# A change to a kernel

A Trainium2 kernel in raw Bass. Each change is traced through the code before it is run; then its result is given, and at the end why.

## The inputs

From the reference program:

~~~python
D_MODEL = 1024
BATCH = 1
SEQ = 1024
DEPTH = 1
DEC_BATCH = 1
DEC_SEQ = 32
PAST_LEN = 512
CHUNK = 64
N_META = 16
D_RG = 1024
N_RG_HEADS = 16
RG_HEAD_DIM = D_RG // N_RG_HEADS
RG_CONV = 4
RG_C = 8.0
D_CV = 1024
CV_CONV = 31
D_MIX = D_RG + D_CV
D_IN = 2 * D_RG + 3 * D_CV
EPS = 1e-6
kernel_name = 'hymba_rglru_conformer_stream_step'
_drawn_inputs = setup_inputs
def setup_inputs(seed: int = 0) -> dict:
    key = jax.random.key(seed)
    ks = jax.random.split(key, 24)
    f32 = jnp.float32
    nrm = lambda k, s, sc: jax.random.normal(k, s, f32) * sc
    u = jax.random.uniform(ks[12], (DEPTH, D_RG), f32, 0.9, 0.999)
    a0 = u ** (1.0 / RG_C)
    lam = jnp.log(a0) - jnp.log1p(-a0)
    return {
        'x_prompt': nrm(ks[0], (BATCH, SEQ, D_MODEL), 1.0),
        'x_sample': nrm(ks[1], (DEC_BATCH, DEC_SEQ, D_MODEL), 1.0),
        'state_rg_h': nrm(ks[2], (DEPTH, DEC_BATCH, D_RG), 0.5),
        'state_rg_conv': nrm(ks[3], (DEPTH, DEC_BATCH, RG_CONV - 1, D_RG), 1.0),
        'state_cv_conv': nrm(ks[4], (DEPTH, DEC_BATCH, CV_CONV - 1, D_CV), 0.5),
        'meta_tokens': nrm(ks[5], (N_META, D_MODEL), 1.0),
        'pre_norm_g': 1.0 + nrm(ks[6], (DEPTH, D_MODEL), 0.02),
        'w_in': nrm(ks[7], (DEPTH, D_MODEL, D_IN), D_MODEL ** -0.5),
        'rg_conv_w': nrm(ks[8], (DEPTH, RG_CONV, D_RG), RG_CONV ** -0.5),
        'rg_conv_b': nrm(ks[9], (DEPTH, D_RG), 0.02),
        'rg_wa': nrm(ks[10], (DEPTH, N_RG_HEADS, RG_HEAD_DIM, RG_HEAD_DIM), RG_HEAD_DIM ** -0.5),
        'rg_ba': nrm(ks[11], (DEPTH, D_RG), 0.02),
        'rg_wx': nrm(ks[13], (DEPTH, N_RG_HEADS, RG_HEAD_DIM, RG_HEAD_DIM), RG_HEAD_DIM ** -0.5),
        'rg_bx': nrm(ks[14], (DEPTH, D_RG), 0.02),
        'rg_lambda': lam,
        'cv_conv_w': nrm(ks[15], (DEPTH, CV_CONV, D_CV), CV_CONV ** -0.5),
        'cv_conv_b': nrm(ks[16], (DEPTH, D_CV), 0.02),
        'cv_ln_g': 1.0 + nrm(ks[17], (DEPTH, D_CV), 0.02),
        'cv_ln_b': nrm(ks[18], (DEPTH, D_CV), 0.02),
        'cv_w_pw2': nrm(ks[19], (DEPTH, D_CV, D_CV), D_CV ** -0.5),
        'cv_b_pw2': nrm(ks[20], (DEPTH, D_CV), 0.02),
        'w_out': nrm(ks[21], (DEPTH, D_MIX, D_MODEL), D_MIX ** -0.5),
        'post_norm_g': 1.0 + nrm(ks[22], (DEPTH, D_MODEL), 0.02),
    }
def setup_inputs(seed=0):
    import zlib
    import numpy as np
    out = dict(_drawn_inputs(seed))
    spreads = {}
    factors = {'rg_ba': 8.0,
     'rg_bx': 8.0,
     'cv_conv_b': 2.737,
     'cv_ln_g': 4.788,
     'cv_ln_b': 5.623,
     'cv_b_pw2': 3.459,
     'post_norm_g': 3.99}
    for name, (base, spread) in spreads.items():
        noise = np.random.default_rng([zlib.crc32(name.encode()), seed]).standard_normal(out[name].shape)
        drawn = base * np.exp(spread * noise) if base else spread * noise
        out[name] = __import__('jax').numpy.asarray(drawn.astype(out[name].dtype))
    for name, factor in factors.items():
        out[name] = (out[name] * factor).astype(out[name].dtype)
    return out
~~~

## The kernel

This version passes the check below. Parts that the changes do not touch are left out, as marked.

~~~python
from contextlib import ExitStack
import numpy as np
import concourse.bass as bass
from concourse import mybir
from concourse.alu_op_type import AluOpType as ALU
F32 = mybir.dt.float32
F32R = mybir.dt.float32r
ACT = mybir.ActivationFunctionType
P = 128
D = 1024
KT = D // P
META, SEQ, DEC = 16, 1024, 32
T = META + SEQ + DEC
TO = SEQ + DEC
EPS = 1e-6
XCH = [(0, 358), (358, 358), (716, 356)]
OCH = 352
assert sum(n for _, n in XCH) == T and 3 * OCH == TO
# ... lines 19 to 22 left out
R_CH = R_LEN // 3
# ... lines 24 to 28 left out
V_SAMPLE_IN = CPAD + META + SEQ + CPAD
V_IN = V_SAMPLE_IN + DEC
C_LEN = SEQ + CPAD + DEC
C_SAMPLE = SEQ + CPAD
C_CH = C_LEN // 3
assert 3 * C_CH == C_LEN and META + C_LEN + CPAD == V_IN
P_CW, P_RW, P_RB, P_BA, P_BX, P_LAM, P_CB, P_LG, P_LB, P_B2, P_PG, P_H0, P_RS, P_CS = (
    0, 31, 35, 36, 37, 38, 39, 40, 41, 42, 43, 44, 45, 48)
PAR = P_CS + CPAD
Q_CW, Q_BA, Q_BX, Q_SP, Q_NSP = PAR, PAR + CW, PAR + CW + 1, PAR + CW + 2, PAR + CW + 3
PARQ = Q_NSP + 1
O_HP, O_HS, O_RP, O_RS, O_CP, O_CS = 0, 1, 2, 5, 8, 38
NOUT = O_CS + CPAD
# ... lines 42 to 49 left out
X_BANK = [0, 2, 6]
LAST_BANK = {"x": [0, 1, 2], "gc": [3, 4, 0], "gr": [0, 7, 3]}
LAST_GATE2_BANK = (3, 4)
MEAN_BANK, VAR_BANK = 1, 4
PW_BANK = [4, 0]
# ... lines 55 to 57 left out
LATE_PW, LATE_OUT = 0, KT
SQ_TILES = [0, 1, 2, 3, 4, 6]
SQ_SLOT = {0: 0, 1: 1, 2: 2, 3: 3, 4: 0, 6: 1, 7: 2}
HI_ACT, HI_DVE = [0, 1, 2, 4, 5, 7], [3, 6]
LO_POOL, LO_DVE = [1, 4, 6], [0, 2, 3, 5, 7]
DER_STEPS = 22
# ... lines 64 to 70 stand in the diff
          y_prompt, y_sample, rg_h_p, rg_c_p, cv_c_p, rg_h_s, rg_c_s, cv_c_s):
    top = [(nc.sbuf_base + 31) // 32 * 32]
    def take(nbytes):
        at = top[0]
        top[0] = at + (nbytes + 31) // 32 * 32
        assert top[0] <= nc.sbuf_usable_end, (top[0], nc.sbuf_usable_end)
        return at
    def at(name, shape, dt, offset):
        return nc.alloc_sbuf_tensor_at(name, [P] + shape, dt, offset=offset)
    def new(name, shape, dt=F32):
        return at(name, shape, dt, take(4 * int(np.prod(shape))))
    act_hi_at = top[0]
    act_hi = new("act_hi", [KT, T], F32R)
    act_lo = new("act_lo", [KT, T], F32R)
    conv_at = take(4 * KT * C_LEN)
    conv_out = at("conv_out", [KT, C_LEN], F32, conv_at)
    yc_lo = at("yc_lo", [KT, C_LEN], F32R, conv_at)
    wstage_at = take(2 * 4 * D)
    wstage = at("wstage", [2, KT, P], F32, wstage_at)
    w_hi = new("w_hi", [2, KT, P], F32R)
    w_lo = new("w_lo", [2, KT, P], F32R)
    w2_at = take(2 * 4 * D)
    w2_hi = at("w2_hi", [KT, P], F32R, w2_at)
    w2_lo = at("w2_lo", [KT, P], F32R, w2_at + 4 * D)
    par = new("par", [KT, PARQ])
    ident = new("ident", [P])
    mean_w = new("mean_w", [P])
    eps_col = new("eps_col", [1])
    WHI = [w_hi[:, 0], w_hi[:, 1], w2_hi[:, :, :]]
    WLO = [w_lo[:, 0], w_lo[:, 1], w2_lo[:, :, :]]
# ... lines 101 to 136 left out
    tanh_g = put("tanh_g", [T])
    cv_in = put("cv_in", [2, V_IN])
    csum = put("csum", [C_LEN])
    assert 4 * D <= 4 * R_LEN
    par_rows = at("par_rows", [D], F32, arena)
    put2, spot = phase(cv_bufs)
    sqs = put2("sqs", [4, C_LEN])
    sq5 = at("sq5", [C_LEN], F32, w2_at)
    rstd_at = spot[0]
    rstd_b = put2("rstd_b", [C_LEN])
    silu_l = at("silu_l", [2, TO], F32, cv_bufs)
    state_rows = at("state_rows", [D], F32, rstd_at)
    assert arena + 4 * KT * TO <= cv_bufs
    yr = at("yr", [KT, TO], F32, arena)
    yr_lo = at("yr_lo", [KT, TO], F32R, arena)
    put3, _ = phase(arena + 4 * KT * TO)
    o_tok = put3("o_tok", [9, D])
    rs_o = put3("rs_o", [2, 9])
    put4, spot = phase(w2_at)
    o_c = put4("o_c", [2, YCH[0][1]])
# ... lines 157 to 164 stand in the diff
    yr_spill = nc.dram_tensor("yr_spill", [KT, P, TO], F32, kind="Internal").ap()
    ctx = ExitStack()
    with ctx:
        def sem(name):
            return ctx.enter_context(nc.semaphore(name))
        x_loaded = [sem(f"x_loaded{i}") for i in range(4)]
# ... lines 171 to 190 left out
        late_los = sem("late_los")
# ... lines 192 to 251 left out
        oproj = sem("oproj")
        half_done = sem("half_done")
        o_copied = sem("o_copied")
        o_sq = sem("o_sq")
        o_ssq = sem("o_ssq")
        ss_done = sem("ss_done")
        o_turned = sem("o_turned")
# ... lines 259 to 266 stand in the diff
        w_pw_v = cv_w_pw2.rearrange("d (k p) e -> p (d k) e", p=P)
        w_out_v = w_out.rearrange("d (h k p) e -> p (d h k) e", h=2, p=P)
        xp_v = x_prompt.rearrange("b t d -> (b t) d")
        xs_v = x_sample.rearrange("b t d -> (b t) d")
        first = P - META
        x_tiles = [[(0, meta_tokens, 0, META), (META, xp_v, 0, first)]]
        for t in range(1, 8):
            x_tiles.append([(0, xp_v, first + (t - 1) * P, P)])
        x_tiles.append([(0, xp_v, SEQ - META, META), (META, xs_v, 0, DEC)])
        x_rows = [P] * 8 + [META + DEC]
        NX = len(x_tiles)
        x_dmas = [len(t) for t in x_tiles]
# ... lines 279 to 286 stand in the diff
                   (P_RS, state_rg_conv[0, 0]), (P_CS, state_cv_conv[0, 0])]
        def hi_done(engine, k):
            if k in HI_DVE:
                engine.wait_ge(v_hi_dve, 2 * HI_DVE.index(k) + 2)
            else:
                engine.wait_ge(v_hi, 2 * HI_ACT.index(k) + 2)
        block = ctx.enter_context(nc.Block())
        @block.sync
        def _(sp):
            def load_x(t):
                for row, src, r0, n in x_tiles[t]:
                    if t >= 4:
                        sp.wait_ge(x_normed, t - 3)
                    sp.dma_start(x_in[row:row + n, t % 4, :], src[r0:r0 + n, :]).then_inc(x_loaded[t % 4], 16)
            def load_w(slot, src):
                sp.dma_start(wstage[:, slot], src).then_inc(w_loaded[slot], 16)
            def w_in_cols(s, c):
                return w_in_v[:, :, bass.ds(c * P + COLUMN[s] * D, P)]
# ... lines 305 to 307 left out
            sp.dma_start(g_bcast[:, :], pre_norm_g.broadcast_to([P, D])).then_inc(g_loaded, 16)
# ... lines 309 to 320 left out
            def loop_loads(c, fst=False, last=False):
# ... lines 322 to 333 left out
                if not fst:
                    sp.wait_ge(y_done, 2 * c)
                    after_reg_wait()
                    sp.dma_start(yr_spill[bass.ds(c - 1, 1)], y_rg[:, :]).then_inc(yr_out, 16)
# ... lines 338 to 342 left out
                sp.dma_start(silu_spill[bass.ds(c, 1)], silu_gc[:, :]).then_inc(sgc_out, 16)
# ... lines 344 to 359 left out
            sp.wait_ge(late_los, LATE_PW + 1)
            load_w(0, w_pw_v[:, :, 2 * P:3 * P])
            sp.wait_ge(late_los, LATE_PW + 2)
            load_w(1, w_pw_v[:, :, 3 * P:4 * P])
            with sp.Fori(0, 2) as p:
                for h in range(2):
                    sp.wait_ge(yc, p * 2 + h + 1)
                    after_reg_wait()
                    sp.dma_start(silu_l[:, h], silu_spill[bass.ds(p * 2 + h + 2, 1)])\
                        .then_inc(silu_loaded[h], 16)
                    sp.wait_ge(late_los, p * 2 + LATE_PW + 3 + h)
                    after_reg_wait()
                    load_w(h, w_pw_v[:, :, bass.ds(p * (2 * P) + (h + 4) * P, P)])
# ... lines 373 to 376 left out
            sp.dma_start(yr[:, :, :], yr_spill.rearrange("k p t -> p k t")).then_inc(yr_in, 16)
            for h in range(2):
                sp.wait_ge(yc, 4 + h + 1)
                sp.dma_start(silu_l[:, h], silu_spill[6 + h]).then_inc(silu_loaded[h], 16)
                sp.wait_ge(late_los, LATE_PW + 7 + h)
                load_w(h, w_out_v[:, (1 - h) * KT:(2 - h) * KT, 0:P])
            with sp.Fori(1, KT) as e:
                for h in range(2):
# ... lines 385 to 408 stand in the diff
            pool.memset(mean_w[:, :], 1.0 / D).then_inc(consts, 1)
            pool.memset(eps_col[:, :], EPS).then_inc(consts, 1)
            pool.memset(gate_h[:, :, :].bitcast(F32), 0.0).then_inc(consts, 1)
            pool.memset(gate_l[:, :, :].bitcast(F32), 0.0).then_inc(consts, 1)
            pool.wait_ge(consts, 5)
            pool.affine_select(out=ident[:, :], in_=ident[:, :], compare_op=ALU.not_equal, fill=1.0,
                               base=0, pattern=[[-1, P]], channel_multiplier=1).then_inc(consts, 1)
            TT = pool.tensor_tensor
            def take_wait():
                pool.sem_inc(pool_steps, 1)
            def w_lo_part(slot, stage, n):
                pool.wait_ge(w_his, n)
                TT(WLO[slot], wstage[:, stage], WHI[slot], ALU.subtract).then_inc(w_los, 1)
            def add_one(d):
                pool.wait_ge(g_read, 2 * d + 2)
                take_wait()
                pool.tensor_scalar(tanh_g[:, :], tanh_g[:, :], 1.0, None, ALU.add).then_inc(one_added, 1)
            def conv_input(d, b):
                pool.wait_ge(v_copied, 3 * d + 3)
                pool.wait_ge(one_added, d + 1)
                for lo, hi, src in ((CPAD, CPAD + META + SEQ, tanh_g[:, 0:META + SEQ]),
                                    (V_SAMPLE_IN, V_IN, tanh_g[:, META + SEQ:T])):
                    TT(cv_in[:, b, lo:hi], src, cv_in[:, b, lo:hi], ALU.mult).then_inc(glu_done, 1)
            def rg_low(c):
# ... lines 433 to 435 left out
                TT(rg_xl[:, :], rg_x[:, :], rg_xh[:, :], ALU.subtract).then_inc(rgxl, 1)
            def y_part(c, gr_reads=None):
                pool.wait_ge(h_done, 2 * c + 2)
                pool.wait_ge(gr_read, gr_reads or 2 * c + 2)
                TT(y_rg[:, 0:SEQ], rb[:, META:META + SEQ], y_rg[:, 0:SEQ], ALU.mult).then_inc(y_done, 1)
                TT(y_rg[:, SEQ:TO], rb[:, R_SAMPLE:R_SAMPLE + DEC], y_rg[:, SEQ:TO], ALU.mult)\
                    .then_inc(y_done, 1)
            def sum_channels(k):
# ... lines 444 to 447 left out
                TT(total, total, conv_out[:, bass.ds(k, 1), :], ALU.add).then_inc(csummed, 1)
            def tile(c, b, second=False, sums=True):
# ... lines 450 to 459 left out
                if second:
                    pool.wait_ge(conv_done, 2)
                    TT(csum[:, :], conv_out[:, 0, :], conv_out[:, 1, :], ALU.add).then_inc(csummed, 1)
                elif sums and not (isinstance(c, int) and c == 1):
                    sum_channels(c - 1)
            def load_par(rows):
                for row, src in rows:
                    pool.dma_start(par_rows[row:row + src.shape[0], :], src).then_inc(par_loaded, 16)
# ... lines 468 to 470 left out
            for m, w in enumerate((rg_wa, rg_wx)):
# ... lines 472 to 478 left out
            pool.memset(rg_in[:, R_SAMPLE_IN + DEC:R_IN + 1], 0.0).then_inc(pads, 1)
# ... lines 480 to 493 left out
            y_part(KT - 2)
            pool.wait_ge(proj, 3 * N_IN)
            for k in LO_POOL:
                hi_done(pool, k)
                TT(act_lo[:, k, 0:SEQ], conv_out[:, k, 0:SEQ], act_hi[:, k, 0:SEQ],
                   ALU.subtract).then_inc(v_lo[0], 1)
                TT(act_lo[:, k, SEQ:TO], conv_out[:, k, C_SAMPLE:C_LEN], act_hi[:, k, SEQ:TO],
                   ALU.subtract).then_inc(v_lo[0], 1)
            y_part(KT - 1, 2 * KT + 1)
            pool.wait_ge(st_rows, 2)
            for dst, row, n in ((rg_h_p[0], O_HP, 1), (rg_h_s[0], O_HS, 1), (rg_c_p[0, 0], O_RP, RPAD),
                                (rg_c_s[0, 0], O_RS, RPAD), (cv_c_p[0, 0], O_CP, CPAD),
# ... lines 506 to 516 stand in the diff
                pe.matmul(out, wh, xh, start=start, stop=False)
                pe.matmul(out, wh, xl, start=False, stop=False)
                return pe.matmul(out, wl, xh, start=False, stop=stop)
            def chunk(s, j, bank=None, between={}):
                bank = BANK[s][j] if bank is None else bank
                c0, n = (META + j * OCH, OCH) if s in ("gr", "gc") else XCH[j]
                w = WSLOT[s]
                for k in range(KT):
                    mm = product(ps[:, bank, 0:n], WHI[w][:, k], WLO[w][:, k],
                                 act_hi[:, k, c0:c0 + n], act_lo[:, k, c0:c0 + n], k == 0, k == KT - 1)
                    if k in between:
                        turn_x(between[k])
                mm.then_inc(proj, 1)
            def turn_x(t):
                rows = x_rows[t]
# ... lines 532 to 534 left out
                for k in range(KT):
                    mm = pe.transpose(ps[:, X_BANK[t % 3] + k // 4, k % 4 * P:k % 4 * P + rows],
                                      x_norm[0:rows, t % 2, k * P:(k + 1) * P], ident[0:rows, 0:rows])
                mm.then_inc(x_turned, 1)
            def gate_chunk(j, banks):
                for m, bank in enumerate(banks):
                    mm = product(ps[:, bank, 0:R_CH], gate_h[:, m], gate_l[:, m],
                                 rg_xh[:, j * R_CH:(j + 1) * R_CH], rg_xl[:, j * R_CH:(j + 1) * R_CH],
                                 True, True)
                    mm.then_inc(gates, 1)
# ... lines 545 to 606 left out
            for k in range(KT):
                mm = pe.transpose(ps[:, 7 * (k // 4), k % 4 * P:k % 4 * P + PAR],
# ... lines 609 to 637 left out
            for j in range(3):
                mm = pe.matmul(ps[:, MEAN_BANK + j, 0:C_CH], mean_w[:, :], csum[:, j * C_CH:(j + 1) * C_CH],
                               start=True, stop=True)
            mm.then_inc(mean_done, 1)
            chunk("gr", 1, LAST_BANK["gr"][1])
            for k in SQ_TILES:
# ... lines 644 to 647 left out
                for j in range(3):
                    mm = pe.matmul(ps[:, VAR_BANK + j, 0:C_CH], mean_w[:, :], sqs[:, SQ_SLOT[k], j * C_CH:(j + 1) * C_CH],
                                   start=(k == 0), stop=(k == SQ_TILES[-1]))
                mm.then_inc(sq_used, 1)
# ... lines 652 to 657 left out
            def pw_pair(p, fst):
                for h in range(2):
                    pe.wait_ge(late_los, p * 2 + LATE_PW + h + 1)
# ... lines 661 to 666 left out
                    for k in range(KT):
# ... lines 668 to 672 left out
                        for j in range(3):
                            mm = product(ps[:, PW_BANK[h] + j, 0:OCH], WHI[h][:, k], WLO[h][:, k],
                                         act_hi[:, k, j * OCH:(j + 1) * OCH],
                                         act_lo[:, k, j * OCH:(j + 1) * OCH], k == 0, k == KT - 1)
                    mm.then_inc(pw, 1)
# ... lines 678 to 688 left out
            for k in range(KT):
                mm = pe.transpose(ps[0:NOUT, 3 + 4 * (k // 4), k % 4 * P:(k % 4 + 1) * P],
                                  states[:, k, :], ident[:, :])
            mm.then_inc(st_turned, 1)
            halves = [(act_hi, yc_lo), (act_lo, yr_lo)]
            def o_steps(h, k, j, start, stop, aside=False):
                hi, lo = halves[h]
                c0, n = YCH[j]
                return product(ps[:, j, 0:n], WHI[h][:, k], WLO[h][:, k],
                               y0_hi[:, c0:c0 + n] if aside else hi[:, k, c0:c0 + n],
                               lo[:, k, c0:c0 + n], start, stop)
            def turn_out(e, j, fst):
                pe.wait_ge(o_copied, e * 3 + j + 1)
                if not fst:
                    pe.wait_ge(o_placed, e * 3 + j - 2)
                for i, (c0, rows) in enumerate(out_tiles[j]):
# ... lines 705 to 719 stand in the diff
                        if h == 0:
                            pe.wait_ge(o_sq, e * 3 - 2 + j)
                        for k in range(KT):
# ... lines 723 to 736 stand in the diff
                for k in range(KT):
                    pe.wait_ge(yl, h * KT + k + 1)
                    for j in range(3):
                        mm = o_steps(h, k, j, h == 0 and k == 0, h == 1 and k == KT - 1,
                                     aside=(h == 0 and k == 0))
                        if h == 1 and k == KT - 1:
                            mm.then_inc(oproj, 1)
                if h == 0:
                    mm.then_inc(half_done, 1)
            pe.wait_ge(st_rows, 2)
# ... lines 747 to 758 stand in the diff
            def take_wait():
                act.sem_inc(act_steps, 1)
            def w_hi_part(slot, stage):
                A(WHI[slot], wstage[:, stage], ACT.Copy).then_inc(w_his, 1)
            act.preload_act_table(ACT.Sqrt)
            act.wait_ge(consts, 6)
            def x_stats(t):
                rows = x_rows[t]
# ... lines 767 to 769 left out
                A(sq_junk[0:rows, :], x_in[0:rows, t % 4, :], ACT.Square,
                  accum_out=sums[0:rows, t:t + 1]).then_inc(x_ss, 1)
                act.wait_ge(x_ss, t + 1)
                A(sums[0:rows, t:t + 1], sums[0:rows, t:t + 1], ACT.Sqrt, scale=1.0 / D,
                  bias=eps_col[0:rows, :]).then_inc(x_rt, 1)
            def x_hi_part(t):
                rows = x_rows[t]
                b = X_BANK[t % 3]
                act.wait_ge(x_turned, t + 1)
                A(act_hi[:, :, t * P:t * P + rows].rearrange("p (b k) t -> p b k t", b=2),
                  ps[:, b:b + 2, :].rearrange("p b (k t) -> p b k t", t=P)[:, :, :, 0:rows],
                  ACT.Copy).then_inc(x_hi, 1)
# ... lines 782 to 794 left out
            for i in range(2):
                A(par[:, 4 * i:4 * i + 4, 0:PAR],
                  ps[:, 7 * i, :].rearrange("p (k n) -> p k n", n=P)[:, :, 0:PAR], ACT.Copy).then_inc(par_ready, 1)
            act.wait_ge(der, 2)
            A(small[:, 1, :], small[:, 1, :], ACT.Exp, scale=-1.0).then_inc(der_exp, 1)
            def gate_tanh(d):
# ... lines 801 to 806 left out
                A(tanh_g[:, 0:716].rearrange("p (j n) -> p j n", j=2), ps[:, bank:bank + 2, 0:358], ACT.Tanh,
                  scale=0.5).then_inc(g_read, 1)
                act.wait_ge(proj, n + 3)
                A(tanh_g[:, 716:T], ps[:, bank + 2, 0:356], ACT.Tanh, scale=0.5).then_inc(g_read, 1)
            def cv_setup(d, b, reuse):
# ... lines 812 to 815 left out
                A(par_cv[:, b:b + 1, :], par[:, bass.ds(d, 1), :], ACT.Copy).then_inc(par_cv_set, 1)
                A(cv_in[:, b:b + 1, CPAD + META + SEQ:V_SAMPLE_IN],
                  par[:, bass.ds(d, 1), P_CS:P_CS + CPAD], ACT.Copy, scale=2.0).then_inc(cv_state_set, 1)
            def copy_v(d, b):
# ... lines 820 to 823 left out
                A(cv_in[:, b, CPAD:CPAD + 716].rearrange("p (j n) -> p j n", j=2),
                  ps[:, banks[0]:banks[0] + 2, 0:358], ACT.Copy).then_inc(v_copied, 1)
                act.wait_ge(proj, n + 3)
                A(cv_in[:, b, CPAD + 716:CPAD + META + SEQ], ps[:, banks[2], 0:324], ACT.Copy).then_inc(v_copied, 1)
                A(cv_in[:, b, V_SAMPLE_IN:V_IN], ps[:, banks[2], 324:356], ACT.Copy).then_inc(v_copied, 1)
            def rg_setup(c, b, fst, reuse):
# ... lines 830 to 832 left out
                A(par_rg[:, b:b + 1, :], par[:, bass.ds(c, 1), :], ACT.Copy).then_inc(par_rg_set, 1)
# ... lines 834 to 846 left out
            def root(c):
                act.wait_ge(q_done, c + 1)
                A(rc[:, :], rc[:, :], ACT.Sqrt, scale=0.25).then_inc(root_done, 1)
            def rg_input(c, b, n, fst, banks=BANK["x"]):
# ... lines 851 to 860 left out
                A(rg_x[:, :], rg_in[:, 0:R_LEN], ACT.Identity, scale=par_rg[:, b, P_RW:P_RW + 1],
                  bias=par_rg[:, b, P_RB:P_RB + 1]).then_inc(rtap0, 1)
# ... lines 863 to 869 left out
            def gates_chunk(c, b, j, banks):
                cols = slice(j * R_CH, (j + 1) * R_CH)
                for m, (bank, dst, bias) in enumerate(zip(banks, (ra, rd), (Q_BA, Q_BX))):
                    act.wait_ge(gates, 6 * c + 2 * j + m + 1)
                    A(dst[:, cols], ps[:, bank, 0:R_CH], ACT.Tanh, scale=0.5,
                      bias=par_rg[:, b, bias:bias + 1]).then_inc(gates_read, 1)
            def decay(c, b, fst):
# ... lines 877 to 880 left out
                A(rb[:, :], ra[:, :], ACT.Tanh, scale=par_rg[:, b, Q_SP:Q_SP + 1],
                  bias=par_rg[:, b, Q_SP:Q_SP + 1]).then_inc(th_done, 1)
                act.wait_ge(th_done, c + 1)
                A(ra[:, :], ra[:, :], ACT.Exp, scale=par_rg[:, b, Q_NSP:Q_NSP + 1],
                  bias=par_rg[:, b, Q_NSP:Q_NSP + 1]).then_inc(a_done, 1)
# ... lines 886 to 964 left out
            for k in range(KT):
# ... lines 966 to 971 left out
                A(sqs[:, SQ_SLOT[k], :], conv_out[:, k, :], ACT.Square).then_inc(squared, 1)
            act.preload_act_table_set("natural_log_exp_and_others")
            act.wait_ge(sq_used, len(SQ_TILES))
            A(rstd_b[:, :].rearrange("p (j n) -> p j n", j=3), ps[:, VAR_BANK:VAR_BANK + 3, 0:C_CH], ACT.Ln,
              bias=eps_col[:, :]).then_inc(ln_rstd, 1)
            act.wait_ge(ln_rstd, 1)
            A(rstd_b[:, :], rstd_b[:, :], ACT.Exp, scale=-0.5).then_inc(ln_rstd, 1)
            act.preload_act_table(ACT.Silu)
            for step, k in (("silu", 0), ("silu", 1), ("hi", 0), ("silu", 2), ("hi", 1), ("silu", 3),
                            ("hi", 2), ("silu", 4), ("silu", 5), ("hi", 4), ("silu", 6), ("hi", 5),
                            ("silu", 7), ("hi", 7)):
                if step == "silu":
                    act.wait_ge(z_done, k + 1)
                    A(conv_out[:, k, :], conv_out[:, k, :], ACT.Silu, scale=par[:, k, P_LG:P_LG + 1],
                      bias=par[:, k, P_LB:P_LB + 1]).then_inc(ln_silu, 1)
                else:
                    act.wait_ge(ln_silu, k + 1)
                    act.wait_ge(proj, 3 * N_IN)
                    A(act_hi[:, k, 0:SEQ], conv_out[:, k, 0:SEQ], ACT.Copy).then_inc(v_hi, 1)
                    A(act_hi[:, k, SEQ:TO], conv_out[:, k, C_SAMPLE:C_LEN], ACT.Copy).then_inc(v_hi, 1)
# ... lines 992 to 1017 left out
            A(y0_hi[:, :], conv_out[:, 0, 0:TO], ACT.Copy).then_inc(yh, 1)
            act.wait_ge(pw, KT)
            for k in range(1, KT):
                act.wait_ge(yc, k + 1)
                A(act_hi[:, k, 0:TO], conv_out[:, k, 0:TO], ACT.Copy).then_inc(yh, 1)
# ... lines 1023 to 1026 left out
            A(act_hi[:, 0, 0:TO], y0_hi[:, :].bitcast(F32), ACT.Copy).then_inc(y0_placed, 1)
            act.wait_ge(st_turned, 1)
            for i in range(2):
                A(state_rows[0:NOUT, i * 512:(i + 1) * 512], ps[0:NOUT, 3 + 4 * i, :], ACT.Copy)\
                    .then_inc(st_rows, 1)
            act.wait_ge(yr_in, 16)
            for k in range(KT):
                A(act_lo[:, k, 0:TO], yr[:, k, :], ACT.Copy).then_inc(yh, 1)
            n_loads = [3 * KT + 1 + KT // 2, 2 * KT + 1 + KT // 2]
            def o_chunk(e, j, fst):
                c0, n = YCH[j]
                act.wait_ge(oproj, e * 3 + j + 1)
                if not (fst and j < 2):
                    act.wait_ge(o_turned, e * 3 + (0, -1, 1)[j])
                take_wait()
                A(o_c[:, j % 2:j % 2 + 1, 0:n], ps[:, j:j + 1, 0:n], ACT.Copy,
                  scale=par[:, bass.ds(e, 1), P_PG:P_PG + 1].rearrange("p a n -> p (a n)"))\
                    .then_inc(o_copied, 1)
                if not (fst and j == 0):
                    act.wait_ge(o_ssq, e * 3 + j)
                A(ps[:, 3, 0:n], ps[:, j, 0:n], ACT.Square).then_inc(o_sq, 1)
            def o_tile(e, fst):
                act.wait_ge(half_done, e + 1)
                act.wait_ge(w_loaded[0], e * 16 + 16 * (n_loads[0] + 1))
                w_hi_part(0, 0)
                for j in range(3):
                    o_chunk(e, j, fst)
                    if j == 1 and not fst:
                        act.wait_ge(oproj, e * 3 + 3)
                        act.wait_ge(w_loaded[1], e * 16 + 16 * (n_loads[1] + 1))
                        w_hi_part(1, 1)
                if fst:
                    act.wait_ge(w_loaded[1], 16 * (n_loads[1] + 1))
                    w_hi_part(1, 1)
            o_tile(0, True)
            with act.Fori(1, KT - 1) as e:
# ... lines 1063 to 1089 stand in the diff
            def w_lo_part(slot, stage, hi_count):
                dve.wait_ge(w_his, hi_count)
                TT(WLO[slot], wstage[:, stage], WHI[slot], ALU.subtract).then_inc(late_los, 1)
            def x_norm_part(t):
                rows = x_rows[t]
                dve.wait_ge(x_rt, t + 1)
                dve.reciprocal(sums[0:rows, t:t + 1], sums[0:rows, t:t + 1]).then_inc(x_rs, 1)
# ... lines 1097 to 1101 left out
                STT(out=x_norm[0:rows, t % 2, :], in0=x_in[0:rows, t % 4, :], scalar=sums[0:rows, t:t + 1],
                    in1=g_bcast[0:rows, :], op0=ALU.mult, op1=ALU.mult).then_inc(x_normed, 1)
            def x_lo_part(t):
                rows = x_rows[t]
                b = X_BANK[t % 3]
                dve.wait_ge(x_hi, t + 1)
                src = ps[:, b:b + 2, :].rearrange("p b (k t) -> p (b k) t", t=P)[:, :, 0:rows]
                TT(act_lo[:, :, t * P:t * P + rows], src, act_hi[:, :, t * P:t * P + rows],
# ... lines 1110 to 1121 left out
            lam = par[:, :, P_LAM]
# ... lines 1123 to 1125 left out
            TT(z, lam, neg, ALU.max).then_inc(der, 1)
# ... lines 1127 to 1140 left out
            TS(par[:, :, Q_NSP], poly, -8.0, None, ALU.mult).then_inc(der, 1)
            TS(par[:, :, Q_CW:Q_CW + CW], par[:, :, P_CW:P_CW + CW], 0.5, None, ALU.mult).then_inc(der, 1)
            TS(par[:, :, Q_BA:Q_BA + 2], par[:, :, P_BA:P_BA + 2], 0.5, None, ALU.mult).then_inc(der, 1)
# ... lines 1144 to 1146 left out
            def tap(d, b, k):
                src, w = cv_in[:, b, META + k:META + k + C_LEN], par_cv[:, b, Q_CW + k:Q_CW + k + 1]
                if k > 0:
                    dve.wait_ge(taps, d * CPAD + k)
                if k == 0:
                    TS(acc, src, w, par_cv[:, b, P_CB:P_CB + 1], ALU.mult, ALU.add).then_inc(taps, 1)
                elif k < CPAD:
                    STT(out=acc, in0=src, scalar=w, in1=acc, op0=ALU.mult,
                        op1=ALU.add).then_inc(taps, 1)
                else:
                    STT(out=conv_out[:, bass.ds(d, 1), :].rearrange("p a n -> p (a n)"), in0=src, scalar=w,
                        in1=acc, op0=ALU.mult, op1=ALU.add).then_inc(conv_done, 1)
# ... lines 1159 to 1161 left out
            def conv_start(d, b, fst):
# ... lines 1163 to 1168 left out
                for o, i in ((O_CP, META + SEQ), (O_CS, V_IN - CPAD)):
                    TS(states[:, bass.ds(d, 1), o:o + CPAD], cv_in[:, b:b + 1, i:i + CPAD],
                       0.5, None, ALU.mult).then_inc(cv_saved, 1)
# ... lines 1172 to 1242 left out
            TT(csum[:, :], csum[:, :], conv_out[:, c, :], ALU.add).then_inc(csummed, 1)
# ... lines 1244 to 1246 left out
            for k in range(KT):
                t = conv_out[:, k, :].rearrange("p (j n) -> p j n", j=3)
                TT(t, t, ps[:, MEAN_BANK:MEAN_BANK + 3, 0:C_CH], ALU.subtract).then_inc(centred, 1)
            dve.wait_ge(squared, 6)
            TT(sqs[:, SQ_SLOT[4], :], sqs[:, SQ_SLOT[4], :], sq5[:, :], ALU.add).then_inc(sq_paired, 1)
            dve.wait_ge(squared, 8)
            TT(sqs[:, SQ_SLOT[6], :], sqs[:, SQ_SLOT[6], :], sqs[:, SQ_SLOT[7], :], ALU.add).then_inc(sq_paired, 1)
# ... lines 1254 to 1263 left out
            for step, k in (("z", 0), ("z", 1), ("z", 2), ("z", 3), ("lo", 0), ("z", 4), ("z", 5),
                            ("lo", 2), ("hi", 3), ("lo", 3), ("z", 6), ("z", 7), ("hi", 6), ("lo", 5),
                            ("lo", 7)):
                if step == "z":
                    TT(conv_out[:, k, :], conv_out[:, k, :], rstd_b[:, :], ALU.mult).then_inc(z_done, 1)
                elif step == "hi":
                    dve.wait_ge(ln_silu, k + 1)
                    dve.wait_ge(proj, 3 * N_IN)
                    dve.tensor_copy(act_hi[:, k, 0:SEQ], conv_out[:, k, 0:SEQ]).then_inc(v_hi_dve, 1)
                    dve.tensor_copy(act_hi[:, k, SEQ:TO], conv_out[:, k, C_SAMPLE:C_LEN]).then_inc(v_hi_dve, 1)
# ... lines 1274 to 1280 left out
            def pw_out(p, last=False):
                for h in range(2):
                    k = p * 2 + h
                    if last and h == 1:
# ... lines 1285 to 1287 left out
                    STT(out=conv_out[:, bass.ds(k, 1), 0:TO].rearrange("p a (j n) -> p (a j) n", j=3),
                        in0=ps[:, PW_BANK[h]:PW_BANK[h] + 3, 0:OCH],
                        scalar=par[:, bass.ds(k, 1), P_B2:P_B2 + 1].rearrange("p a n -> p (a n)"),
                        in1=silu_l[:, h].rearrange("p (j n) -> p j n", j=3), op0=ALU.add,
                        op1=ALU.mult).then_inc(yc, 1)
                    if last and h == 1:
# ... lines 1294 to 1296 left out
            def yc_low(k):
                dve.wait_ge(yh, k + 1)
                TT(yc_lo[:, k, 0:TO], conv_out[:, k, 0:TO], y0_hi[:, :] if k == 0 else act_hi[:, k, 0:TO],
# ... lines 1300 to 1307 left out
                pw_out(p)
            pw_out(KT // 2 - 1, last=True)
            for k in range(4, KT):
                yc_low(k)
            for k in range(KT):
                dve.wait_ge(yh, KT + k + 1)
# ... lines 1314 to 1325 stand in the diff
                dve.wait_ge(o_sq, e * 3 + j + 1)
                if fst:
                    dve.tensor_copy(ssq[:, c0:c0 + n], ps[:, 3, 0:n]).then_inc(o_ssq, 1)
                else:
                    dve.wait_ge(o_ssq, e * 3 + j - 2)
                    TT(ssq[:, c0:c0 + n], ssq[:, c0:c0 + n], ps[:, 3, 0:n], ALU.add).then_inc(o_ssq, 1)
            w_lo_part(0, 0, N_OUT + 3)
            dve.wait_ge(st_out, 16 * 6)
            for j in range(3):
                add_squares(0, j, True)
            w_lo_part(1, 1, N_OUT + 4)
            for j in range(2):
                place(0, j)
            with dve.Fori(1, KT - 1) as e:
                place(e - 1, 2)
                w_lo_part(0, 0, e * 2 + N_OUT + 3)
                add_squares(e, 0, False)
                add_squares(e, 1, False)
                place(e, 0)
                w_lo_part(1, 1, e * 2 + N_OUT + 4)
                add_squares(e, 2, False)
# ... lines 1347 to 1379 stand in the diff
_OUTS = [(1, SEQ, D), (1, DEC, D), (1, 1, D), (1, 1, RPAD, D), (1, 1, CPAD, D),
         (1, 1, D), (1, 1, RPAD, D), (1, 1, CPAD, D)]
def kernel(**inputs):
    import concourse.bacc as bacc
    from concourse.bass_utils import run_bass_kernel_spmd
# ... lines 1385 to 1390 left out
    for i, shape in enumerate(_OUTS):
# ... lines 1392 to 1395 left out
~~~

## The check

Each version is built for the chip and then run in the instruction-level simulator with its race detector on. The run must end, and the outputs must be finite and agree with the reference within bounds. A version can fail by a data race, a semaphore race, a deadlock, NaN or inf, wrong values, a read of memory that it has not written, or a refusal by the build. The simulator fills memory that was never written with NaN and refuses most reads of bytes that still belong to an earlier tile.

## Change 1, to the kernel above

~~~diff
--- before.py
+++ after.py
@@ -64,7 +64,7 @@
 RTAPS_AT = [(0, 22), (1, 27), (2, 30), (4, 3), (5, 7), (6, 10), (7, 7)]
 IXQ_AT = [(1, 11), (2, 15), (3, 18), (4, 23), (5, 27), (6, 30), (7, 28)]
 SCAN_AT = [(1, 16), (2, 20), (3, 23), (4, 28), (5, 29), (7, 3), None]
-YCH = [(0, 384), (384, 384), (768, 288)]
+YCH = [(640, 416), (256, 384), (0, 256)]
 def build(nc, x_prompt, x_sample, state_rg_h, state_rg_conv, state_cv_conv, meta_tokens, pre_norm_g,
           w_in, rg_conv_w, rg_conv_b, rg_wa, rg_ba, rg_wx, rg_bx, rg_lambda, cv_conv_w, cv_conv_b,
           cv_ln_g, cv_ln_b, cv_w_pw2, cv_b_pw2, w_out, post_norm_g,
@@ -157,8 +157,15 @@
     ssq = put4("ssq", [TO])
     assert spot[0] <= w2_at + 2 * 4 * D
     y0_hi = at("y0_hi", [TO], F32R, w2_at)
-    x_res0 = at("x_res0", [2, D], F32, wstage_at)
-    x_res2 = at("x_res2", [7, D], F32, act_hi_at)
+    def in_columns(buf, k):
+        return buf[:, k:k + 4, YCH[0][0]:YCH[0][0] + D // 4]
+    act_x = at("act_x", [2 * KT, T], F32, act_hi_at)
+    x_res = at("x_res", [4, D // 4], F32, wstage_at)
+    last_sq = at("last_sq", [YCH[0][1]], F32, wstage_at + 4 * D)
+    X_HOME = [x_res[:, :, :], in_columns(act_x, 0), in_columns(act_x, 4), in_columns(conv_out, 0),
+              in_columns(conv_out, 4), in_columns(act_x, 8), in_columns(act_x, 12), in_columns(yr, 0),
+              in_columns(yr, 4)]
+    X_AFTER = [0, 1, 1, 1, 1, 2, 2, 2, 2]
     ps = nc.alloc_psum_tensor("ps", [P, 8, 512], F32)
     acc = ps[:, ACC_BANK:8, :].rearrange("p b n -> p (b n)")[:, 0:C_LEN]
     silu_spill = nc.dram_tensor("silu_spill", [KT, P, TO], F32, kind="Internal").ap()
@@ -259,8 +266,9 @@
         o_placed = sem("o_placed")
         ss_root = sem("ss_root")
         ss_rs = sem("ss_rs")
-        o_scaled = sem("o_scaled")
-        y_ready = [sem("y_ready_dve"), sem("y_ready_pool")]
+        last_half = sem("last_half")
+        last_sqd = sem("last_sqd")
+        y_ready = sem("y_ready")
         xr_loaded = [sem(f"xr_loaded{j}") for j in range(3)]
         y_stored = sem("y_stored")
         w_in_v = w_in.rearrange("d (k p) e -> p (d k) e", p=P)
@@ -279,8 +287,9 @@
         assert first + 7 * P == SEQ - META
         def x_landed(t):
             return 16 * sum(x_dmas[u] for u in range(t % 4, t + 1, 4))
-        out_tiles = [[(0, P), (128, P), (256, P)], [(384, P), (512, P), (640, P)],
-                     [(768, P), (896, P), (1024, DEC)]]
+        out_tiles = [[(640, P), (768, P), (896, P), (SEQ, DEC)], [(256, P), (384, P), (512, P)],
+                     [(0, P), (128, P)]]
+        tile_base = [0, 4, 7]
         par_src = [(P_CW, cv_conv_w[0]), (P_RW, rg_conv_w[0]), (P_RB, rg_conv_b), (P_BA, rg_ba),
                    (P_BX, rg_bx), (P_LAM, rg_lambda), (P_CB, cv_conv_b), (P_LG, cv_ln_g),
                    (P_LB, cv_ln_b), (P_B2, cv_b_pw2), (P_PG, post_norm_g), (P_H0, state_rg_h[0]),
@@ -385,24 +394,30 @@
                     sp.wait_ge(late_los, LATE_OUT + 2 * e - 1 + h)
                     after_reg_wait()
                     load_w(h, w_out_v[:, (1 - h) * KT:(2 - h) * KT, bass.ds(e * P, P)])
-            flat = [t for j in out_tiles for t in j]
             sp.wait_ge(late_los, LATE_OUT + 2 * KT)
-            for n in range(2):
-                c0, rows = flat[n]
-                sp.dma_start(x_res0[0:rows, n], xp_v[c0:c0 + rows, :]).then_inc(xr_loaded[0], 16)
-            sp.wait_ge(half_done, KT)
-            for n in range(2, 9):
-                c0, rows = flat[n]
-                src, r0 = (xp_v, c0) if c0 < SEQ else (xs_v, 0)
-                sp.dma_start(x_res2[0:rows, n - 2], src[r0:r0 + rows, :]).then_inc(xr_loaded[n // 3], 16)
-            for n, (c0, rows) in enumerate(flat):
-                dst, r0 = (y_prompt[0], c0) if c0 < SEQ else (y_sample[0], 0)
-                if n % 3 < 2:
-                    sp.wait_ge(y_ready[0], n // 3 * 2 + n % 3 + 1)
-                else:
-                    sp.wait_ge(y_ready[1], n // 3 + 1)
-                sp.dma_start(dst[r0:r0 + rows, :], o_tok[0:rows, n]).then_inc(y_stored, 16)
-            sp.wait_ge(y_stored, 16 * len(flat))
+            for j, tiles in enumerate(out_tiles):
+                for i, (c0, rows) in enumerate(tiles):
+                    n = tile_base[j] + i
+                    src, r0 = (xp_v, c0) if c0 < SEQ else (xs_v, 0)
+                    if X_AFTER[n] == 1:
+                        sp.wait_ge(last_half, 1)
+                    elif X_AFTER[n] == 2:
+                        sp.wait_ge(oproj, 3 * (KT - 1) + 1)
+                    sp.dma_start(X_HOME[n][0:rows], src[r0:r0 + rows, :].rearrange("t (a n) -> t a n", a=4))\
+                        .then_inc(xr_loaded[j], 16)
+            for j, tiles in enumerate(out_tiles):
+                for i, (c0, rows) in enumerate(tiles):
+                    n = tile_base[j] + i
+                    dst, r0 = (y_prompt[0], c0) if c0 < SEQ else (y_sample[0], 0)
+                    if j < 2:
+                        sp.wait_ge(y_ready, n + 1)
+                        sp.dma_start(dst[r0:r0 + rows, :], o_tok[0:rows, n]).then_inc(y_stored, 16)
+                    else:
+                        for h in range(2):
+                            cols = slice(h * (D // 2), (h + 1) * (D // 2))
+                            sp.wait_ge(y_ready, tile_base[2] + 2 * i + h + 1)
+                            sp.dma_start(dst[r0:r0 + rows, cols], o_tok[0:rows, n, cols]).then_inc(y_stored, 16)
+            sp.wait_ge(y_stored, 16 * (tile_base[2] + 4))
         @block.gpsimd
         def _(pool):
             pool.memset(ident[:, :], 0.0).then_inc(consts, 1)
@@ -506,11 +521,6 @@
                                 (cv_c_s[0, 0], O_CS, CPAD)):
                 pool.dma_start(dst, state_rows[row:row + n, :]).then_inc(st_out, 16)
             pool.wait_ge(st_out, 16 * 6)
-            for j in range(3):
-                n, rows = 3 * j + 2, out_tiles[j][2][1]
-                pool.wait_ge(xr_loaded[j], 16 * 3)
-                pool.wait_ge(o_scaled, j + 1)
-                TT(o_tok[0:rows, n], o_tok[0:rows, n], x_res2[0:rows, n - 2], ALU.add).then_inc(y_ready[1], 1)
         @block.tensor
         def _(pe):
             def product(out, wh, wl, xh, xl, start, stop):
@@ -705,15 +715,20 @@
                     mm = pe.transpose(ps[0:rows, 4 + j, i * P:(i + 1) * P],
                                       o_c[:, j % 2, i * P:i * P + rows], ident[:, :])
                 mm.then_inc(o_turned, 1)
-            def token_sums(j):
-                pe.wait_ge(o_ssq, 3 * (KT - 1) + j + 1)
+            def earlier_sums(j):
+                pe.wait_ge(o_ssq, 3 * (KT - 2) + j + 1)
                 if j > 0:
-                    pe.wait_ge(ss_root, 3 * j)
+                    pe.wait_ge(ss_root, tile_base[j])
                 for i, (c0, rows) in enumerate(out_tiles[j]):
-                    mm = pe.matmul(ps[0:rows, 7, i:i + 1], ssq[:, c0:c0 + rows], mean_w[:, 0:1],
-                                   start=(i == 0), stop=True, skip_group_check=True)
+                    pe.matmul(ps[0:rows, 7, i:i + 1], ssq[:, c0:c0 + rows], mean_w[:, 0:1],
+                              start=(i == 0), stop=False, skip_group_check=True)
+            def last_sums(j):
+                pe.wait_ge(last_sqd, j + 1)
+                for i, (c0, rows) in enumerate(out_tiles[j]):
+                    mm = pe.matmul(ps[0:rows, 7, i:i + 1], last_sq[:, i * P:i * P + rows], mean_w[:, 0:1],
+                                   start=False, stop=True, skip_group_check=True)
                 mm.then_inc(ss_done, 1)
-            def o_tile(e, first, last):
+            def o_tile(e, first):
                 for h in range(2):
                     pe.wait_ge(late_los, e * 2 + LATE_OUT + 1 + h)
                     for j in range(3):
@@ -723,14 +738,32 @@
                             mm = o_steps(h, k, j, h == 0 and k == 0, h == 1 and k == KT - 1)
                             if h == 1 and j > 0 and k == 2:
                                 turn_out(e, j - 1, False)
-                            if h == 1 and j > 0 and k == 3 and last:
-                                token_sums(j - 1)
                         if h == 0 and j == 2:
                             mm.then_inc(half_done, 1)
                         if h == 0 and j == 0:
                             turn_out(e - 1, 2, first)
                         if h == 1:
                             mm.then_inc(oproj, 1)
+            def last_o_tile():
+                e = KT - 1
+                for j in range(3):
+                    pe.wait_ge(o_sq, e * 3 - 2 + j)
+                    for h in range(2):
+                        if j == 0:
+                            pe.wait_ge(late_los, e * 2 + LATE_OUT + 1 + h)
+                        for k in range(KT):
+                            mm = o_steps(h, k, j, h == 0 and k == 0, h == 1 and k == KT - 1)
+                            if h == 0 and j > 0 and k == 2:
+                                last_sums(j - 1)
+                                turn_out(e, j - 1, False)
+                            if h == 1 and k == 5:
+                                earlier_sums(j)
+                        if h == 0 and j == 0:
+                            mm.then_inc(last_half, 1)
+                            turn_out(e - 1, 2, False)
+                    mm.then_inc(oproj, 1)
+                last_sums(2)
+                turn_out(e, 2, False)
             pe.wait_ge(yc, KT)
             for h in range(2):
                 pe.wait_ge(late_los, LATE_OUT + 1 + h)
@@ -747,12 +780,10 @@
             for j in range(2):
                 turn_out(0, j, True)
             pe.wait_ge(y0_placed, 1)
-            o_tile(1, True, False)
+            o_tile(1, True)
             with pe.Fori(2, KT - 1) as e:
-                o_tile(e, False, False)
-            o_tile(KT - 1, False, True)
-            turn_out(KT - 1, 2, False)
-            token_sums(2)
+                o_tile(e, False)
+            last_o_tile()
         @block.scalar
         def _(act):
             A = act.activation
@@ -1063,27 +1094,32 @@
                 o_tile(e, False)
             e = KT - 1
             act.preload_act_table(ACT.Sqrt)
+            def last_squares(j):
+                n = YCH[j][1]
+                act.wait_ge(oproj, 3 * e + j + 1)
+                if j > 0:
+                    act.wait_ge(ss_done, j)
+                A(last_sq[:, 0:n], ps[:, j, 0:n], ACT.Square).then_inc(last_sqd, 1)
+            def last_copy(j):
+                n = YCH[j][1]
+                act.wait_ge(o_turned, e * 3 + (0, -1, 1)[j])
+                A(o_c[:, j % 2, 0:n], ps[:, j, 0:n], ACT.Copy, scale=par[:, e, P_PG:P_PG + 1])\
+                    .then_inc(o_copied, 1)
             def roots(j):
                 act.wait_ge(ss_done, j + 1)
-                for i, (c0, rows) in enumerate(out_tiles[j]):
-                    n = 3 * j + i
-                    A(rs_o[0:rows, 0, n:n + 1], ps[0:rows, 7, i:i + 1], ACT.Sqrt,
-                      bias=eps_col[0:rows, :]).then_inc(ss_root, 1)
-            def scaled(j):
-                n, rows = 3 * j + 2, out_tiles[j][2][1]
-                act.wait_ge(o_placed, 3 * e + j + 1)
-                act.wait_ge(ss_rs, n + 1)
-                A(o_tok[0:rows, n], o_tok[0:rows, n], ACT.Copy, scale=rs_o[0:rows, 1, n:n + 1])\
-                    .then_inc(o_scaled, 1)
-            o_chunk(e, 0, False)
+                n, whole = tile_base[j], sum(rows == P for c0, rows in out_tiles[j])
+                A(rs_o[:, 0, n:n + whole], ps[:, 7, 0:whole], ACT.Sqrt, bias=eps_col[:, :]).then_inc(ss_root, whole)
+                if j == 0:
+                    A(rs_o[0:DEC, 0, 3:4], ps[0:DEC, 7, 3:4], ACT.Sqrt, bias=eps_col[0:DEC, :]).then_inc(ss_root, 1)
+            last_squares(0)
+            last_copy(0)
             roots(0)
-            o_chunk(e, 1, False)
-            scaled(0)
+            last_squares(1)
+            last_copy(1)
             roots(1)
-            o_chunk(e, 2, False)
-            scaled(1)
+            last_squares(2)
+            last_copy(2)
             roots(2)
-            scaled(2)
         @block.vector
         def _(dve):
             STT, TT, TS = dve.scalar_tensor_tensor, dve.tensor_tensor, dve.tensor_scalar
@@ -1314,12 +1350,10 @@
                 TT(yr_lo[:, k, :], yr[:, k, :], act_lo[:, k, 0:TO], ALU.subtract).then_inc(yl, 1)
             def place(e, j):
                 dve.wait_ge(o_turned, e * 3 + j + 1)
-                n = len(out_tiles[j])
-                if j == 2:
-                    n -= 1
-                    dve.tensor_copy(o_tok[0:DEC, 8:9, bass.ds(e * P, P)],
-                                    ps[0:DEC, 6:7, n * P:(n + 1) * P])
-                dve.tensor_copy(o_tok[:, 3 * j:3 * j + n, bass.ds(e * P, P)],
+                n = 3 if j < 2 else 2
+                if j == 0:
+                    dve.tensor_copy(o_tok[0:DEC, 3:4, bass.ds(e * P, P)], ps[0:DEC, 4:5, n * P:(n + 1) * P])
+                dve.tensor_copy(o_tok[:, tile_base[j]:tile_base[j] + n, bass.ds(e * P, P)],
                                 ps[:, 4 + j, 0:n * P].rearrange("p (a n) -> p a n", n=P)).then_inc(o_placed, 1)
             def add_squares(e, j, fst):
                 c0, n = YCH[j]
@@ -1347,33 +1381,30 @@
                 place(e, 1)
             e = KT - 1
             def rstd(j):
-                for i, (c0, rows) in enumerate(out_tiles[j]):
-                    n = 3 * j + i
-                    dve.wait_ge(ss_root, n + 1)
-                    dve.reciprocal(rs_o[0:rows, 1, n:n + 1], rs_o[0:rows, 0, n:n + 1]).then_inc(ss_rs, 1)
-            def y_tile(n):
-                dve.wait_ge(o_placed, 3 * e + n // 3 + 1)
-                dve.wait_ge(xr_loaded[n // 3], 16 * 3)
-                dve.wait_ge(ss_rs, n + 1)
-                x = x_res0[:, n] if n < 2 else x_res2[:, n - 2]
-                STT(out=o_tok[:, n], in0=o_tok[:, n], scalar=rs_o[:, 1, n:n + 1], in1=x,
-                    op0=ALU.mult, op1=ALU.add).then_inc(y_ready[0], 1)
+                n, whole = tile_base[j], sum(rows == P for c0, rows in out_tiles[j])
+                dve.wait_ge(ss_root, n + len(out_tiles[j]))
+                dve.reciprocal(rs_o[:, 1, n:n + whole], rs_o[:, 0, n:n + whole]).then_inc(ss_rs, 1)
+                if j == 0:
+                    dve.reciprocal(rs_o[0:DEC, 1, 3:4], rs_o[0:DEC, 0, 3:4]).then_inc(ss_rs, 1)
+            def y_part(j, i, a0, a1):
+                n, rows = tile_base[j] + i, out_tiles[j][i][1]
+                dve.wait_ge(o_placed, 3 * e + j + 1)
+                dve.wait_ge(xr_loaded[j], 16 * len(out_tiles[j]))
+                dve.wait_ge(ss_rs, j + 2)
+                o = o_tok[0:rows, n].rearrange("p (a n) -> p a n", a=4)[:, a0:a1]
+                STT(out=o, in0=o, scalar=rs_o[0:rows, 1, n:n + 1], in1=X_HOME[n][0:rows, a0:a1],
+                    op0=ALU.mult, op1=ALU.add).then_inc(y_ready, 1)
             place(e - 1, 2)
-            add_squares(e, 0, False)
-            place(e, 0)
-            rstd(0)
-            y_tile(0)
-            add_squares(e, 1, False)
-            place(e, 1)
-            y_tile(1)
-            rstd(1)
-            y_tile(3)
-            add_squares(e, 2, False)
+            for j in range(2):
+                place(e, j)
+                rstd(j)
+                for i in range(len(out_tiles[j])):
+                    y_part(j, i, 0, 4)
             place(e, 2)
-            y_tile(4)
             rstd(2)
-            y_tile(6)
-            y_tile(7)
+            for i in range(2):
+                for a in (0, 2):
+                    y_part(2, i, a, a + 2)
 _INS = ["x_prompt", "x_sample", "state_rg_h", "state_rg_conv", "state_cv_conv", "meta_tokens", "pre_norm_g",
         "w_in", "rg_conv_w", "rg_conv_b", "rg_wa", "rg_ba", "rg_wx", "rg_bx", "rg_lambda", "cv_conv_w",
         "cv_conv_b", "cv_ln_g", "cv_ln_b", "cv_w_pw2", "cv_b_pw2", "w_out", "post_norm_g"]
~~~

### Trace

1. Hunks in order.
- `YCH` becomes (640,416), (256,384), (0,256). It feeds `o_c`, `o_steps`, `o_chunk` and `add_squares`.
- New SBUF aliases: `act_x` over `act_hi`, `x_res` over wstage slot 0, `last_sq` over wstage slot 1, and `X_HOME`/`X_AFTER`.
- Semaphores: `last_half` and `last_sqd` are added, `o_scaled` goes, and `y_ready` becomes single.
- `out_tiles` holds 4+3+2 tiles and `tile_base` is 0,4,7.
- SP: residual loads and stores are rewritten.
- Pool: its residual add is removed.
- PE: `token_sums` splits into `earlier_sums` and `last_sums` (bank 7). The last tile runs j outermost.
- ACT: `last_squares`, `last_copy`, and grouped `roots`.
- DVE: `place`, `rstd`, `y_part` and the tail.

2. Space. `o_c` takes 2·416·4 = 3328 bytes and `ssq` 4224, so 7552 in all. `assert spot[0] <= w2_at + 2 * 4 * D` allows 8192. `y0_hi` shares these bytes as before. ACT's copy out of `y0_hi` precedes its own later `yh` increments, which DVE awaits before `yl`, which PE awaits before `oproj`; PE's aside reads precede `oproj` too, and `o_chunk` awaits it. `x_res` takes 4096 bytes of slot 0. `last_sq` takes 1664 of slot 1.

3. Do chunks and tiles agree? Chunk 0 starts at 640, and its tiles 640, 768, 896, 1024 sit at i·128 = 0, 128, 256, 384, the last with 32 rows, ending at 416. Chunk 1 has tiles 256, 384, 512. Chunk 2 has 0, 128. `turn_out` fills bank 4 up to column 512, exactly one bank. `place` for j=0 copies `ps[0:DEC, 4:5, 384:512]` to tile 3 and three whole tiles to 0:3; j=1 fills 4:7 and j=2 fills 7:9. Everything transposed is placed, and nothing unwritten is read.

4. Does `act_x` line up with `act_hi` and `act_lo`? `act_hi` takes 4·8·1072 = 34304 bytes, a multiple of 32, so `act_lo` follows directly and rows 8..15 of `act_x` are `act_lo`. `conv_out`/`yc_lo` and `yr`/`yr_lo` share offsets and widths. `in_columns` touches columns 640:896 only.

5. May a residual load overwrite an operand still in use? In the last tile j=0 reads columns 640:1056, j=1 reads 256:640, j=2 reads 0:256. Half h=0 reads `act_hi` and `yc_lo`; h=1 reads `act_lo` and `yr_lo`. `last_half` is attached to the final matmul of h=0, j=0, and gates n=1..4, which land in `act_hi` and `conv_out`. `oproj >= 22` gates n=5..8, which land in `act_lo` and `yr`. Matmuls complete in order per the Trainium skill's TensorE page, so the increment covers earlier reads. n=0 goes to wstage slot 0 after `late_los >= 24`, past the last reading of either stage.

6. Is `last_sq` safe on its first write? ACT waits `oproj >= 22`, and PE had waited `late_los` 23 and 24 before that increment, so DVE's last reading of slot 1 is finished. Rewrites wait `ss_done >= j`, set by the matmul that read it.

7. PE's last tile, e=7. `o_sq` waits are 19, 20, 21, the squares of tile 6. Sequence:
- j=0: h0, `last_half`, `turn_out(6,2)` (o_copied 21, o_placed 18), h1 with `earlier_sums(0)` (o_ssq 19), oproj 22.
- j=1: `last_sums(0)` (last_sqd 1), `turn_out(7,0)` (o_copied 22, o_placed 19), `earlier_sums(1)` (o_ssq 20, ss_root 4), oproj 23.
- j=2: `last_sums(1)`, `turn_out(7,1)` (23, 20), `earlier_sums(2)` (21, ss_root 7), oproj 24; then `last_sums(2)` and `turn_out(7,2)` (24, 21).

`mm` inside the helpers is local, so the outer `mm` is still the projection matmul.

8. Is there a cycle with ACT? ACT runs squares(0) (oproj 22), copy(0) (o_turned 21, already issued), roots(0) (ss_done 1). PE's `last_sums(0)` needs only last_sqd 1, issued earlier, and `turn_out(7,0)` needs copy(0). squares(1) needs oproj 23, which needs ss_root 4 from roots(0). copy(1) awaits o_turned 20, roots(1) awaits ss_done 2, squares(2) awaits oproj 24 behind ss_root 7, copy(2) awaits o_turned 22, and roots(2) follows `last_sums(2)`. Every needed event precedes its waiter. PE needs DVE only up to `place(6,2)`, which awaits o_turned 21.

9. Is the split sum right in PSUM? For i=0, `start` clears the written bits of bank 7 on all four quadrants; columns 1..3 are then overwritten by the `start=False` writes, and `last_sums` adds on set bits. The PSUM page describes exactly this idiom with disjoint columns. No other matmul writes bank 7 between the two parts. `ssq` holds tiles 0..6 and `last_sq` tile 7, so the mean is complete. ACT's bank 7 reads are fenced by ss_done before and ss_root after.

10. Grouped roots: `ps[:, 7, 0:whole]` covers columns with all 128 rows written, and the 32-row column 3 is read on 0:DEC only. ss_root goes 3, 4, 7, 9; `rstd` waits 4, 7, 9. ss_rs goes 2, 3, 4, matching `j + 2`. Is `then_inc(ss_root, whole)` legal? The skill's overview lists compute semaphores as incrementing by 1, and the printed code shows no compute increment above 1. The Trainium skill does not say that a builder refuses a larger value here, so this stays the one open doubt.

11. DVE tail. xr_loaded waits are 64, 48, 32, against 4, 3, 2 loads, each the full total, so no partial count can satisfy them. `y_part` operands are `[rows,4,256]` on both sides, starting at partition 0, with a [rows,1] scalar. The loads do not depend on DVE.

12. Stores: y_ready reaches 7 after tiles 0..6; then halves give 8, 9, 10, 11, matching `tile_base[2] + 2 * i + h + 1`. The halves 0:2 and 2:4 of four 256-column blocks match 512 columns. y_stored expects 16·11, and 7+4 stores are issued.

13. Removed waits. `half_done` now reaches 7 (initial tile plus e=1..6); the largest printed wait is `e + 1` = 7. `o_sq` and `o_ssq` stop at 21, which their waiters match. Pool's `o_scaled` wait goes with its producer. Weights in slots 0 and 1 persist through the last tile, because no load follows e=7.

14. Weighing. No data race, missing producer or unmet wait was found. The riskiest new access is the residual load into live operand columns, closed by `mm.then_inc(last_half, 1)` and the `oproj` wait together with the disjoint `YCH` columns. The multi-unit compute increment leaves a small chance of a refusal. The forecast is a pass.

Verdict before the run: it passes the check (chance of passing: 84 in 100).

### Result

The version passed the check. It also gave the right result on a Trainium2 chip.

## Why change 1 passed

A near version failed with a data race:

~~~text
PsumBankConflict: PSUM bank conflict (core 0): DVE READ(ps) and the earlier Activation READ(ps) both use PSUM bank 2, partitions 0-31, and nothing orders them: the earlier instruction is Activation instruction #433 and engine DVE is only synchronized with Activation instructions through #432.
Prior Instruction I-4129 : ACT Activation wait:S[ss_done]>=2 out=[dt.float32@last_sq_103_set:[[416, 128], [1, 256]]] in=[dt.float32@ps_set+1024:[[4096, 128], [1, 256]], 0, 1, 0] func=ActivationFunctionType.Square  update:S[last_sqd]++1
[cut]
~~~

From that version to this one:

~~~diff
--- before.py
+++ after.py
@@ -1103,5 +1103,5 @@
             def last_copy(j):
                 n = YCH[j][1]
-                act.wait_ge(o_turned, e * 3 + (0, -1)[j])
+                act.wait_ge(o_turned, e * 3 + (0, -1, 1)[j])
                 A(o_c[:, j % 2, 0:n], ps[:, j, 0:n], ACT.Copy, scale=par[:, e, P_PG:P_PG + 1])\
                     .then_inc(o_copied, 1)
@@ -1119,4 +1119,5 @@
             roots(1)
             last_squares(2)
+            last_copy(2)
             roots(2)
         @block.vector
@@ -1400,8 +1401,4 @@
                 for i in range(len(out_tiles[j])):
                     y_part(j, i, 0, 4)
-            dve.wait_ge(oproj, 3 * e + 3)
-            dve.wait_ge(o_turned, 3 * e + 1)
-            TS(o_c[:, 0, 0:YCH[2][1]], ps[:, 2, 0:YCH[2][1]], par[:, e, P_PG:P_PG + 1], None, ALU.mult)\
-                .then_inc(o_copied, 1)
             place(e, 2)
             rstd(2)
~~~

The riskiest place is PSUM bank 2 in the final output tile. Chunk 2's projection there is read twice: by `last_squares(2)` for the token norm, and again for the gain-scaled copy into `o_c`. Here `last_copy(2)` puts the second reading on ACT too, right after the first. ACT's queue is strict FIFO (the PSUM page), so no two engines meet. The index `(0, -1, 1)[j]` makes that copy wait for `o_turned` 22, when `turn_out(7, 0)` has finished with `o_c` slot 0.

The near version did the second reading on DVE: `TS(o_c[:, 0, 0:YCH[2][1]], ps[:, 2, 0:YCH[2][1]], ...)`. It waited for `oproj` 24 and `o_turned` 22, both incremented by PE, and not for `last_sqd`, which the Square increments. The message names the Square with `ss_done>=2`, on bank 2, 256 columns, output `last_sq`: that is `last_squares(2)`. The DVE instruction is not named, but this `TS` is the only DVE reading of bank 2 in the printed tail; `place` reads banks 4 to 6.

The deciding rule is the message's, and the PSUM page's: two engines on one bank and quadrant need an order, even when both only read.

The residual loads hold by `late_los` 24 for tile 0, and by `last_half`, `oproj` 22 and the disjoint `YCH` columns for the others.

The trace in hindsight. The forecast was right. Steps 5, 7 and 8 carried it: the column split of the loads and the PE/ACT ordering both hold. Step 8 listed `copy(2) awaits o_turned 22` but the trace never asked which engines read banks 0 to 2 after `oproj`, the risk that the near version shows.

Step 11 is false: "The loads do not depend on DVE". SP waits for `late_los` 24 before the first load, and DVE's `w_lo_part` increments that semaphore; DVE issues the last increment inside its loop, before the tail that waits for the loads. The same step's "`[rows,4,256]` on both sides" holds only for tiles 0 to 6: the four `y_part(2, i, a, a + 2)` calls work on `[rows,2,256]`, still alike on both sides.

The doubt in step 10 over `then_inc(ss_root, whole)` is settled for counts 3 and 2: the build took it and the chip's result was right.

To carry over. When a tail reads one PSUM bank twice, check that both reads sit on one in-order engine or that the later engine is ordered after the earlier read, for instance by a wait on the earlier reader's own semaphore; a wait on the producing matmul does not order two readers.
